# A change to a kernel

A Trainium2 kernel in raw Bass. Each change is traced through the code before it is run; then its result is given, and at the end why.

## The inputs

From the reference program:

~~~python
D_MODEL = 1024
BATCH = 1
SEQ = 512
DEPTH = 1
GRID_W = 64
CTX_LEN = 256
N_Q_HEADS = 8
N_KV_HEADS = 2
HEAD_DIM = 64
GROUP = N_Q_HEADS // N_KV_HEADS
ATTN_DIM = N_Q_HEADS * HEAD_DIM
KV_DIM = N_KV_HEADS * HEAD_DIM
CONV_DIM = D_MODEL - ATTN_DIM
MIX_DIM = ATTN_DIM + CONV_DIM
CONV_K = 3
OFF_K = ATTN_DIM
OFF_V = OFF_K + KV_DIM
OFF_B = OFF_V + KV_DIM
OFF_C = OFF_B + CONV_DIM
OFF_U = OFF_C + CONV_DIM
MIX_IN_DIM = OFF_U + CONV_DIM
D_FF = 2816
N_MOD = 9
ROPE_THETA = 10000.0
Q_BLOCK = 128
ATTN_SCALE = HEAD_DIM ** -0.5
EPS = 1e-6
D_MIX = D_MODEL
RET_HEADS = 4
RET_WIDTH = D_MIX // 2
RET_DK = RET_WIDTH // RET_HEADS
RET_DV = RET_WIDTH // RET_HEADS
GLA_HEADS = 4
GLA_WIDTH = D_MIX - RET_WIDTH
GLA_DV = GLA_WIDTH // GLA_HEADS
GLA_DK = GLA_DV // 2
GLA_RANK = 16
GLA_GATE_NORM = 16.0
CHUNK = 64
ROPE_BASE = 10000.0
N_KEYS = 128
N_EXPERTS = N_KEYS * N_KEYS
PEER_HEADS = 8
PEER_TOPK = 16
PEER_DQ = 256
PEER_BLOCK = 128
N_MOD_2 = 6
IN_COLS = sum(IN_SIZES)
def setup_inputs(seed=0):
    out = dict(first_inputs(seed))
    for name, value in second_inputs(seed + 1).items():
        if name != "x":
            out[name + "_2"] = value
    return out
def setup_inputs(seed=0):
    import zlib
    import numpy as np
    out = dict(_drawn_inputs(seed))
    spreads = {}
    factors = {'norm_ffn1': 4.836,
     'q_norm': 8.0,
     'k_norm': 8.0,
     'attn_out_norm': 3.888,
     'conv_out_norm': 3.896,
     'norm_ffn2': 5.283,
     'norm1_w_2': 5.11,
     'norm2_w_2': 4.561,
     'gla_gk_bias_f_2': 7.121,
     'gla_gk_bias_b_2': 7.716,
     'norm_f_w_2': 2.837}
    for name, (base, spread) in spreads.items():
        noise = np.random.default_rng([zlib.crc32(name.encode()), seed]).standard_normal(out[name].shape)
        drawn = base * np.exp(spread * noise) if base else spread * noise
        out[name] = __import__('jax').numpy.asarray(drawn.astype(out[name].dtype))
    for name, factor in factors.items():
        out[name] = (out[name] * factor).astype(out[name].dtype)
    return out
~~~

## The kernel

This version passes the check below. Parts that the changes do not touch are left out, as marked.

~~~python
from contextlib import ExitStack
import concourse.bass as bass
import numpy as np
from concourse import mybir
F32 = mybir.dt.float32
F32R = mybir.dt.float32r
U32 = mybir.dt.uint32
I32 = mybir.dt.int32
ALU = mybir.AluOpType
ACT = mybir.ActivationFunctionType
AX_X = mybir.AxisListType.X
ds = bass.ds
P = 128
D = 1024
KD = D // P
T = 512
C = 256
TC = T + C
HALF = TC // 2
FF = 2816
FT = FF // P
EPS = 1e-6
W_RING = 4
TILE = KD * P
SLOT = 4096
# ... lines 26 to 34 stand in the diff
CHUNK = 64
NCH = T // CHUNK
GATE_NORM = 16.0
PEER_H, PEER_K, N_KEYS = 8, 16, 128
SLOTS = PEER_H * PEER_K
RING = 8
CREDIT = 2
UNIT = {}
# ... lines 43 to 49 left out
    UNIT[_name] = _at
# ... lines 51 to 64 left out
TILE_FREE = [0] * W_RING + TILE_END[:-W_RING]
# ... lines 66 to 77 left out
N_BIAS = ADA_TILES + MOD_TILES
CONST = {}
# ... lines 80 to 86 stand in the diff
N_DX, N_DC = 896, 640
N_DIST = T + N_DC
# ... lines 89 to 93 left out
def constants():
    t = np.zeros((P, N_CONST), np.float32)
    def put(name, value):
        at, n = CONST[name]
        t[:, at:at + n] = value
    p = np.arange(P)
    put("ident", np.eye(P))
    put("ones", 1.0)
    put("blk64", (p[:, None] // 64 == p[None, :] // 64) / 64)
    pairs, halves = np.zeros((P, P)), np.zeros((P, P))
    pairs[p[0::2] + 1, p[0::2]], pairs[p[0::2], p[0::2] + 1] = -1.0, 1.0
    halves[p[:64] + 64, p[:64]], halves[p[:64], p[:64] + 64] = -1.0, 1.0
    put("swap_pairs", pairs)
    put("swap_halves", halves)
    for kv in range(KV_HEADS):
        put(f"dup{kv}", p[:, None] == kv * 64 + p[None, :] % 64)
    same = p[:, None] // CHUNK == p[None, :] // CHUNK
    put("causal_f", same & (p[:, None] <= p[None, :]))
    put("causal_b", same & (p[:, None] >= p[None, :]))
    reset = np.ones(TC)
# ... lines 114 to 119 stand in the diff
        put(f"mean{n}", 1.0 / n)
    tok, rope = np.arange(T), []
    for name, dim, place in (("pairs", HD, (p % 64) // 2), ("halves", 128, p % 64)):
        n = dim // 4
        inv = (np.float32(10000.0) ** (-np.arange(n, dtype=np.float32) / n)).astype(np.float32)
        ang = np.concatenate([(tok // 64).astype(np.float32)[:, None] * inv,
                              (tok % 64).astype(np.float32)[:, None] * inv], 1).T
# ... lines 127 to 132 stand in the diff
            return ctx.enter_context(nc.sbuf_tensor(name, [parts, cols], dt))
        def sb_split(name, cols):
# ... lines 135 to 138 left out
        def sem(name):
            return ctx.enter_context(nc.semaphore(name))
        acc = pb("acc", [P, 4, 512])
        mod_ps = pb("mod_ps", [P, 512])
        sums = pb("sums", [P, 2, 512])
        misc = pb("misc", [P, 512])
        cst = sb("cst", N_CONST)
# ... lines 146 to 148 left out
        modw = sb("modw", 2 * TILE)
        arena, arena_parts = sb_split("arena", 17148)
        vec = sb("vec", 256)
        cond = sb("cond", 32)
        mods = sb("mods", 2 * N_BIAS)
# ... lines 154 to 157 left out
        tmp = sb("tmp", TC)
        rows1, rows2 = tmp[:, 0:P], tmp[:, P:2 * P]
        logs = tmp
# ... lines 161 to 167 stand in the diff
        def v_(name, j=0, n=1):
            at = ROWS[name][0] + j
            return vec[:, at:at + n]
        ident, ones = c_("ident"), c_("ones")
# ... lines 172 to 176 left out
        hi512r, lo512r = (hid_parts[:, KD * TC * i:KD * TC * i + KD * T].rearrange("p (j t) -> p j t", j=KD) for i in range(2))
# ... lines 178 to 184 stand in the diff
        hgate = halfg[:, :].rearrange("p (n k c) -> p n k c", n=2, k=KD)
        sq = squares[:, :].rearrange("p (s t) -> p s t", s=2)
        def ar(at, *shape):
            n = int(np.prod(shape))
            v = arena[:, at:at + n]
            if len(shape) == 2:
                return v.rearrange("p (a b) -> p a b", a=shape[0])
            if len(shape) == 3:
                return v.rearrange("p (a b c) -> p a b c", a=shape[0], b=shape[1])
            return v
        def hi(at, *shape):
            n = int(np.prod(shape))
            v = hid[:, at:at + n]
            if len(shape) == 2:
                return v.rearrange("p (a b) -> p a b", a=shape[0])
# ... lines 200 to 207 stand in the diff
        sg = squares[:, 0:1024].rearrange("p (s t) -> p s t", s=2)
        qT, kT = ar(0, 4, T), ar(2048, TC)
        kdup, vtok = ar(2816, 2, TC), ar(4352, 6, P)
# ... lines 211 to 221 left out
        DX, DC = hi(3072, 2, N_DX), hi(4864, 2, N_DC)
# ... lines 223 to 246 left out
        stage = [pm(1232 + 16 * i, 16).bitcast(U32) for i in range(2)]
# ... lines 248 to 250 left out
        tok_loaded, tok2_loaded = sem("tok_loaded"), sem("tok2_loaded")
        const_loaded, vec_loaded = sem("const_loaded"), sem("vec_loaded")
        dist_loaded, keys_loaded = sem("dist_loaded"), sem("keys_loaded")
        w_loaded = [sem(f"w_loaded{i}") for i in range(W_RING)]
# ... lines 255 to 264 stand in the diff
        sq_ready, sq_used, rstd_ready = sem("sq_ready"), sem("sq_used"), sem("rstd_ready")
        h_scaled, h_ready, x1_ready = sem("h_scaled"), sem("h_ready"), sem("x1_ready")
        silu_ready = sem("silu_ready")
        dve_step, act_step = sem("dve_step"), sem("act_step")
        normed = sem("normed")
        copied = sem("copied")
        negmax_ready, exp_ready, prob_ready = sem("negmax_ready"), sem("exp_ready"), sem("prob_ready")
        probT_ready, probT_act, probT_dve = sem("probT_ready"), sem("probT_act"), sem("probT_dve")
        o_ready, o_copied = sem("o_ready"), sem("o_copied")
        mods_ready, conv_ready = sem("mods_ready"), sem("conv_ready")
        pairs_loaded, halves_loaded = sem("pairs_loaded"), sem("halves_loaded")
        decay_abs, decay_exp, la_ready, ln_ready = sem("decay_abs"), sem("decay_exp"), sem("la_ready"), sem("ln_ready")
        dist_arg, dist_exp, dist_done = sem("dist_arg"), sem("dist_exp"), sem("dist_done")
        gla_arg, gla_exp, gla_kd, gla_qk = sem("gla_arg"), sem("gla_exp"), sem("gla_kd"), sem("gla_qk")
        gla_states, gla_o = sem("gla_states"), sem("gla_o")
        rowsrc_ready, tile_read, tile_done = sem("rowsrc_ready"), sem("tile_read"), sem("tile_done")
        down_loaded = [sem(f"down_loaded{i}") for i in range(RING)]
        up_loaded = [sem(f"up_loaded{i}") for i in range(RING)]
# ... lines 283 to 292 left out
        def pairs(eng, steps, body, first=0):
            for s in range(first):
                body(s // 2, s % 2)
            if steps // 2 > first // 2:
                with eng.Fori(first // 2, steps // 2) as i:
                    for p in range(2):
                        body(i, p)
            if steps % 2:
                body(steps // 2, 0)
        def emptied(eng, u):
            eng.wait_ge(acc_free[u % 2], u // 2 + CREDIT)
        @block.tensor
        def _(pe):
            n = Tally()
            for p in range(2):
                pe.sem_inc(acc_free[p], 1)
# ... lines 309 to 311 left out
            def product(o, w, x, k, last):
                return nc.tensor.matmul(o, w, x, start=(k == 0), stop=(k == last))
            def stat(tiles, t, weights):
                for j in range(tiles):
# ... lines 316 to 321 left out
                    else:
                        for hf in range(2):
                            mm = product(sums[:, hf, 0:HALF], weights, sq[:, s, hf * HALF:(hf + 1) * HALF], j, tiles - 1)
# ... lines 325 to 336 stand in the diff
                nc.tensor.matmul(o, wh, low, start=False, stop=False)
                return nc.tensor.matmul(o, wl, high, start=False, stop=last)
# ... lines 339 to 349 left out
            nc.tensor.transpose(misc[:, 0:N_ROWS], rows1[0:N_ROWS, :], ident[0:N_ROWS, 0:N_ROWS])
            nc.tensor.transpose(misc[:, 128:128 + N_BIAS], rows2[0:N_BIAS, :],
# ... lines 352 to 368 stand in the diff
                        b = 2 * (u0 % 2)
                        pe.wait_ge(acc_free[u0 % 2], i * halves + (u0 // 2 + 1))
                        for m in range(2):
                            s = s0 + 2 * sub + m
                            if hf == 0:
                                pe.wait_ge(w_ready, i * 4 + (s + 1))
                            for k in range(KD):
                                if isinstance(i, int) and q == 0 and m == 0:
                                    pe.wait_ge(h_ready, h_before + k + 1)
# ... lines 378 to 394 stand in the diff
                    for hf in range(halves):
                        u0 = base + p * halves + hf
                        b = 2 * (u0 % 2)
                        pe.wait_ge(acc_free[u0 % 2], i * halves + (u0 // 2 + 1))
                        for f in range(FT):
# ... lines 400 to 411 stand in the diff
                for hf in range(halves):
                    for i, k in enumerate(order):
                        if arriving and hf == 0:
# ... lines 415 to 492 left out
            stat(4, T, c_("mean512"))
            for t in range(KD):
# ... lines 495 to 501 stand in the diff
                to_features(UNIT["tokens2"] + r, tok2[:, r, :])
            stat(KD, T, c_("mean1024"))
            stat(KD, TC, c_("mean1024"))
# ... lines 505 to 564 left out
            for d in range(2):
                base = UNIT[f"gla{d}"]
# ... lines 567 to 593 left out
                def gla_out(h):
                    emptied(pe, base + 5 + h)
                    for r in range(4):
                        nc.tensor.matmul(banks[h][:, r * P:(r + 1) * P], gv[:, r, h * P:(h + 1) * P],
                                         gP[:, h % 2, r * P:(r + 1) * P], start=(d == 0 and r == 0), stop=False,
                                         skip_group_check=True)
# ... lines 600 to 666 left out
                    nc.tensor.matmul(acc[:, b + hf, :], c_("zero"), cst[:, 0:512], start=True, stop=False, skip_group_check=True)
# ... lines 668 to 677 left out
                    mm = nc.tensor.matmul(acc[:, b + hf, :], c_("zero"), cst[:, 0:512], start=False, stop=True, skip_group_check=True)
                mm.then_inc(tile_done, 1)
        @block.scalar
        def _(act):
# ... lines 682 to 693 left out
            def halves(o):
# ... lines 695 to 709 left out
            def shift(norm, high, low, tile, t, stage):
                act.wait_ge(mods_ready, stage)
# ... lines 712 to 721 left out
            def ahead(s):
                s += W_RING
                if s < N_TILES:
# ... lines 725 to 762 stand in the diff
            for name in ("q_norm", "k_norm"):
                for hf in range(2):
                    at = ROWS[name][0]
                    act.dma_start(rows1[at:at + 1, hf * 64:(hf + 1) * 64], a[name]).then_inc(vec_loaded, 16)
            act.dma_start(rows2[0:ADA_TILES, :], flat(a["b_ada"]).rearrange("(r q) -> r q", q=P)).then_inc(vec_loaded, 16)
            act.dma_start(rows2[ADA_TILES:N_BIAS, :], flat(a["b_mod_2"]).rearrange("(r q) -> r q", q=P)).then_inc(vec_loaded, 16)
            act.dma_start(dec[:, 0:4], a["ret_decay_f_2"].to_broadcast([P, 4])).then_inc(vec_loaded, 16)
            act.dma_start(dec[:, 4:8], a["ret_decay_b_2"].to_broadcast([P, 4])).then_inc(vec_loaded, 16)
# ... lines 771 to 776 stand in the diff
                run(x_[:, :, r * P:(r + 1) * P], wide(b).rearrange("p (j t) -> p j t", j=KD), ACT.Copy).then_inc(acc_free[u % 2], 1)
            act.wait_ge(vec_ready, 1)
            for blk, pair in enumerate((("c", "c_ctx"), ("c_2", "c_ctx_2"))):
                for w, name in enumerate(pair):
                    run(cnd[:, blk, :, w], v_(name, 0, KD), ACT.Silu).then_inc(cond_ready, 1)
# ... lines 782 to 785 left out
            run(dec[:, 16:24], dec[:, 8:16], ACT.Exp, scale=-1.0).then_inc(decay_exp, 1)
# ... lines 787 to 796 stand in the diff
            shift(1, hi768r, lo768, 3 * KD, TC, 2)
            def take(name, t, o, func=ACT.Copy, cols=T):
# ... lines 799 to 831 left out
            for step in range(32 + 4):
# ... lines 833 to 847 left out
                if step >= 7 and (step - 7) % 4 == 0 or step == 35:
# ... lines 849 to 851 left out
                    run(mixT[rows, h // 2, :], misc[rows, :], ACT.Copy).then_inc(o_copied, 1)
# ... lines 853 to 862 left out
            def behind(name):
                s = TILE_OF[name]
                for j in range(KD - W_RING):
                    ahead(s + j)
# ... lines 867 to 873 stand in the diff
                emptied(act, UNIT["tokens2"])
                emptied(act, UNIT["tokens2"] + 1)
# ... lines 876 to 939 left out
            for d in range(2):
                base = UNIT[f"gla{d}"]
# ... lines 942 to 1012 left out
            for t in range(4):
                first = t * PEER_H
# ... lines 1015 to 1021 left out
        def _(dve):
# ... lines 1023 to 1031 left out
            def free(ins, u):
                ins.then_inc(acc_free[u % 2], 1)
            def wide(b, cols=1024):
                return acc[:, b:b + 2, :].rearrange("p a n -> p (a n)")[:, 0:cols]
            def halves(o):
# ... lines 1037 to 1040 left out
            def scale(norm, high, low, part, t, tile):
                kinds = ((0, 0, T), (1, T, TC))[:1 if t == T else 2]
                for j in range(KD + 1):
                    if j < KD:
                        for c, lo, up_to in kinds:
                            ins = V.scalar_tensor_tensor(low[:, j, lo:up_to], x_[:, j, lo:up_to], gain[:, norm, j, c:c + 1], rstd[:, lo:up_to],
                                                         ALU.mult, ALU.mult)
                        ins.then_inc(h_scaled, 1)
                    if j >= 1:
                        dve.wait_ge(h_high, 8 * norm + j)
                        for c, lo, up_to in kinds:
                            ins = V.scalar_tensor_tensor(part[:, j - 1, lo:up_to], low[:, j - 1, lo:up_to],
                                                         mod[:, tile + j - 1, c:c + 1], high[:, j - 1, lo:up_to], ALU.add, ALU.subtract)
                        ins.then_inc(h_ready, 1)
            def low_of(part, y, high, j, count):
# ... lines 1056 to 1065 stand in the diff
                for norm, name, tile in gain_of:
                    ins = V.scalar_tensor_tensor(gain[:, norm], mod[:, tile:tile + KD, :], 1.0,
                                                 v_(name, 0, KD).unsqueeze(2).to_broadcast([P, KD, 2]), ALU.add, ALU.mult)
                for ffn, tile in half_of:
# ... lines 1070 to 1108 stand in the diff
                        u0 = base + p * sides + hf
                        dve.wait_ge(acc_ready, i * 2 * sides + (u0 + 1))
                        at, b = 0, 2 * (u0 % 2)
                        parts = [(0, 0, T)] if sides == 1 else [(0, 0, HALF)] if hf == 0 else [(0, HALF, T), (1, T, TC)]
                        for kind, lo, hi_ in parts:
                            x1 = resid[:, ds(i * 2 * TC + (p * TC + lo), hi_ - lo)]
                            ins = V.scalar_tensor_tensor(x1, acc[:, b, at:at + hi_ - lo],
                                                         halfg[:, ds(i * 4 + (16 * ffn + 2 * p + kind), 1)], x1,
# ... lines 1117 to 1124 stand in the diff
                b = unit(u)
                free(V.tensor_copy(x_[:, :, r * P:(r + 1) * P], wide(b).rearrange("p (j t) -> p j t", j=KD)), u)
            dve.wait_ge(vec_turned, 1)
            V.tensor_copy(vec[:, 0:N_ROWS], misc[:, 0:N_ROWS])
            V.tensor_copy(vec[:, 128:128 + N_BIAS], misc[:, 128:128 + N_BIAS]).then_inc(vec_ready, 1)
# ... lines 1130 to 1135 stand in the diff
            dve.wait_ge(decay_exp, 1)
            z, s_, s2, series, least = (dec[:, 16 + 8 * i:24 + 8 * i] for i in range(5))
            link(V.tensor_scalar(s2, z, 2.0, None, ALU.add))
# ... lines 1139 to 1142 left out
            for odd in range(17, 1, -2):
                link(V.scalar_tensor_tensor(series, series, 1.0 / odd, s2, ALU.add, ALU.mult))
            link(V.scalar_tensor_tensor(series, series, 1.0, s_, ALU.add, ALU.mult))
            link(V.tensor_scalar(least, dec[:, 0:8], 0.0, None, ALU.min))
# ... lines 1147 to 1156 stand in the diff
            b = unit(u)
            free(V.tensor_copy(halves(sq[:, 0, :]), acc[:, b:b + 2, 0:HALF]), u)
# ... lines 1159 to 1165 left out
            for t in range(5):
                width, dst = (T, qT[:, t, :]) if t < 4 else (TC, kT)
# ... lines 1168 to 1193 left out
            for step in range(32 + 3):
# ... lines 1195 to 1206 left out
                if step >= 3:
# ... lines 1208 to 1211 left out
                    V.tensor_copy(probT[:, (u // 4) % 2, 3:6, (u % 4) * P:(u % 4 + 1) * P],
                                  sums[:, 1, 0:HALF].rearrange("p (r n) -> p r n", r=3)).then_inc(probT_dve, 1)
# ... lines 1214 to 1218 left out
            def gated_residual(name, gate_tile):
                for j in range(KD):
                    u = UNIT[name] + j
                    b = unit(u)
                    free(V.scalar_tensor_tensor(x_[:, j, 0:T], acc[:, b, :], mod[:, gate_tile + j, 0:1], x_[:, j, 0:T],
                                                ALU.mult, ALU.add), u)
# ... lines 1225 to 1231 stand in the diff
            for r in range(2):
# ... lines 1233 to 1261 left out
            def distances(h):
                x1 = DX[:, h % 2, :]
# ... lines 1264 to 1293 left out
            for d in range(2):
                base = UNIT[f"gla{d}"]
# ... lines 1296 to 1300 left out
                else:
                    link(ins)
                    for pr in range(2):
                        G4 = chunks(gG[:, pr, 0:T])
                        ins = V.tensor_tensor(chunks(gE[:, pr, 0:T]), G4[:, :, CHUNK - 1:CHUNK].to_broadcast([P, NCH, CHUNK]), G4, ALU.subtract)
                    link(ins)
                    for pr in range(2):
                        ins = V.tensor_tensor(gE[:, pr, 0:T], gE[:, pr, 0:T], la[:, d, pr, 0:T], ALU.add)
# ... lines 1309 to 1313 left out
                    V.scalar_tensor_tensor(gqz[:, h, :], gq[:, h // 2, :], c_("head_rows")[:, h % 2:h % 2 + 1], e[:, h // 2, 0:T],
                                           ALU.mult, ALU.mult).then_inc(gla_qk, 1)
# ... lines 1316 to 1319 left out
                for pr in range(2):
                    if d == 0:
                        G4 = chunks(gG[:, pr, 0:T])
                        V.tensor_tensor(chunks(gE[:, pr, 0:T]), G4[:, :, CHUNK - 1:CHUNK].to_broadcast([P, NCH, CHUNK]), G4, ALU.subtract)
                        ins = V.tensor_tensor(gE[:, pr, T:TC], gG[:, pr, TC - 1:TC].to_broadcast([P, C]), gG[:, pr, T:TC], ALU.subtract)
                    else:
                        ins = V.tensor_tensor(gE[:, pr, :], gG[:, pr, :], la[:, d, pr, :], ALU.subtract)
# ... lines 1327 to 1336 left out
                for pr in range(2):
                    u = base + 3 + pr
                    b = unit(u)
                    for i in range(NCH - 1):
                        c = order[i]
                        ins = V.scalar_tensor_tensor(gS[:, pr, order[i + 1], :], gS[:, pr, c, :], gla_decay[:, pr, c:c + 1],
# ... lines 1343 to 1379 left out
            def topk(i):
                done = [0]
                def step(ins):
                    done[0] += 1
                    ins.then_inc(topk_step, 1)
                    dve.wait_ge(topk_step, i * TOPK_STEPS + done[0])
                    dve.sem_inc(dve_go, 1)
# ... lines 1387 to 1415 left out
                for m in range(2):
                    half = pick[:, 16 * m:16 * m + 16, :]
                    ins = V.tensor_tensor(half, half, key_no[:, 16 * m:16 * m + 16].unsqueeze(1).to_broadcast([P, 16, 16]), ALU.mult)
# ... lines 1419 to 1434 left out
            def weights(i):
# ... lines 1436 to 1507 left out
        def _(sp):
            sp.sem_inc(tile_read, CREDIT)
            def features(w):
                return w.rearrange("(k p) n -> p k n", p=P)
            def tile_load(s, w, col, cols=P, free=None):
                if free is None:
                    free = TILE_FREE[s]
# ... lines 1515 to 1521 left out
            def ffn_in(name, w, halves):
                s0 = TILE_OF[name]
                def step(i):
                    for f in range(2):
                        for m in range(2):
                            s = s0 + 2 * f + m
                            free = TILE_FREE[s] if isinstance(i, int) else i * 2 * halves + (UNIT[name] + (f - 1) * halves)
                            tile_load(s, w, i * 256 + (f * P + m * FF), free=free)
                step(0)
                with sp.Fori(1, FT // 2) as i:
                    step(i)
            def ffn_out(name, w, units):
                def step(i, p):
                    it = i * 2 + p
                    if isinstance(i, int):
                        sp.wait_ge(acc_ready, UNIT[name])
                    else:
                        sp.wait_ge(acc_ready, it * units + (UNIT[name] - units))
                    for m in range(2):
                        f = slice(11 * m, 11 * m + 11)
                        sp.dma_start(Wf[:, p, f, :], w.rearrange("(f p) n -> p f n", p=P)[:, f, ds(it * P, P)]).then_inc(f_loaded[p], 16)
                pairs(sp, 8, step, first=2)
            for r in range(4):
                sp.dma_start(tok[:, r, :], a["x"][0][r * P:(r + 1) * P, :]).then_inc(tok_loaded, 16)
            for r in range(2):
                sp.dma_start(tok[:, 4 + r, :], a["ctx"][0][r * P:(r + 1) * P, :]).then_inc(tok_loaded, 16)
            for name in ("c", "c_ctx", "norm_ffn1", "norm_mix", "attn_out_norm", "conv_out_norm", "norm_ffn2",
                         "final_norm", "c_2", "c_ctx_2", "norm1_w_2", "norm2_w_2", "norm_f_w_2",
# ... lines 1550 to 1559 stand in the diff
            sp.wait_ge(acc_ready, UNIT["rope_q"])
            sp.dma_start(hid[:, 0:2 * T], a["rope"][:, 0:2 * T]).then_inc(pairs_loaded, 16)
            stage_load("mix_out", a["w_mix_out"][0])
            sp.wait_ge(acc_ready, UNIT["ffn2_in"])
            for r in range(2):
                sp.dma_start(tok2[:, r, :], a["ctx_2"][0][r * P:(r + 1) * P, :]).then_inc(tok2_loaded, 16)
# ... lines 1566 to 1568 left out
            sp.wait_ge(acc_ready, UNIT["rope_r"])
            sp.dma_start(hid[:, 1152:1152 + 2 * T], a["rope"][:, 2 * T:4 * T]).then_inc(halves_loaded, 16)
            sp.dma_start(dist, a["dist"]).then_inc(dist_loaded, 16)
            stage_load("w_out", a["w_out_2"][0])
            sp.wait_ge(acc_ready, UNIT["w_out"] + 1)
# ... lines 1574 to 1577 left out
            for t in range(4):
                sp.wait_ge(fin_ready, t + 1)
                sp.dma_start(out[0][t * P:(t + 1) * P, :], fin).then_inc(out_stored, 16)
            sp.wait_ge(out_stored, 4 * 16)
def kernel(**inputs):
    import concourse.bacc as bacc
# ... lines 1584 to 1590 stand in the diff
    out = nc.dram_tensor("out", (1, T, D), F32, kind="ExternalOutput").ap()
# ... lines 1592 to 1594 left out
~~~

## The check

Each version is built for the chip and then run in the instruction-level simulator with its race detector on. The run must end, and the outputs must be finite and agree with the reference within bounds. A version can fail by a data race, a semaphore race, a deadlock, NaN or inf, wrong values, a read of memory that it has not written, or a refusal by the build. The simulator fills memory that was never written with NaN and refuses most reads of bytes that still belong to an earlier tile. The race detector takes semaphore waits and drains, with what follows from them, as order. Queue order serves between TensorE's matmuls and transposes, except in the row-tile case below; on another engine it does not order a compute instruction's write after an earlier compute instruction's read, whatever the distance. It also counts as data races, when nothing orders them, two engines on one PSUM bank and 32-partition quadrant, reads included; two matmuls from different row tiles of one tiling mode into one bank and quadrant; and two Pool instructions in which different Q7 cores both read or both write the same 16 partitions, the cores being counted from each operand's start partition. A wait on an engine's compute instruction covers its earlier compute instructions. Most reads of SBUF or PSUM bytes last written under another tensor's name are refused, padding included.

## Change 1, to the kernel above

~~~diff
--- before.py
+++ after.py
@@ -26,9 +26,13 @@
 FIRST_MODS = 2 * KD
 ADA_TILES = 9 * KD
 MOD_TILES = 6 * KD
-ADA_LATER, MOD_PER_SLOT = ADA_TILES - FIRST_MODS, (5, 4)
-MOD_LOOPS = ((0, 2, 2), (2, 5, 1))
-N_LATER = ADA_LATER + MOD_TILES
+MOD_COLS = 4 * P
+ADA_GROUPS, MOD_GROUPS = ADA_TILES * P // MOD_COLS, MOD_TILES * P // MOD_COLS
+N_GROUPS = ADA_GROUPS + MOD_GROUPS
+FIRST_GROUPS = FIRST_MODS * P // MOD_COLS
+FIRST_HALVES = 2 * FIRST_GROUPS
+ADA_STEPS = (ADA_GROUPS - FIRST_GROUPS) // 2
+OUT_HALVES = FIRST_HALVES + 2 * FT
 HEADS, KV_HEADS, HD = 8, 2, 64
 RET_SCALE = 128 ** -0.5
 GLA_SCALE = 64 ** -0.5
@@ -80,7 +84,7 @@
 _at = 0
 for _name, _n in (("ident", P), ("ones", P), ("blk64", P), ("swap_pairs", P), ("swap_halves", P),
                   ("dup0", P), ("dup1", P), ("causal_f", P), ("causal_b", P), ("chunk_reset", TC),
-                  ("head_rows", 2), ("iota16", 16), ("eps", 1), ("zero", P), ("mean1024", P), ("mean512", P), ("mean128", P)):
+                  ("head_rows", 2), ("sel", 2), ("iota16", 16), ("eps", 1), ("zero", P), ("mean1024", P), ("mean512", P), ("mean128", P)):
     CONST[_name] = (_at, _n)
     _at += _n
 N_CONST = _at
@@ -114,6 +118,7 @@
     reset[0:T:CHUNK], reset[T] = 0.0, 0.0
     put("chunk_reset", reset[None, :])
     put("head_rows", np.stack([p < 64, p >= 64], 1) * GLA_SCALE)
+    put("sel", np.stack([p % 32 == 0, p % 32 == 1], 1))
     put("iota16", np.arange(16)[None, :])
     put("eps", EPS)
     for n in (1024, 512, 128):
@@ -127,6 +132,12 @@
         rope += [np.cos(ang)[place], np.sin(ang)[place]]
     dist = np.arange(N_DIST)[None, :] - 384 - p[:, None]
     return {"const": t, "dist": dist.astype(np.float32), "rope": np.concatenate(rope, 1).astype(np.float32)}
+def grouped(inputs):
+    out = {}
+    for name in ("w_ada", "w_mod_2"):
+        w = np.asarray(inputs[name])
+        out[name] = w.reshape(KD, P, -1, MOD_COLS).transpose(2, 1, 0, 3).reshape(-1, P, KD * MOD_COLS)
+    return out
 def build(nc, a, out):
     with ExitStack() as ctx:
         def sb(name, cols, dt=F32, parts=P):
@@ -161,7 +172,7 @@
         dec = sb("dec", 80)
         gkup = sb("gkup", 2 * 256, parts=32)
         small = sb("small", 24)
-        partials = sb("partials", 2 * 2 * P)
+        modrows = sb("modrows", MOD_COLS)
         def c_(name, parts=P):
             at, n = CONST[name]
             return cst[0:parts, at:at + n]
@@ -178,7 +189,7 @@
         Wlor, Whir = (wring_parts[:, SLOT * i:SLOT * (i + 1)].rearrange("p (s k n) -> p s k n", s=W_RING, k=KD) for i in range(2))
         mix_hir, mixTr, y_hir, yTr = (arena_parts[:, at:at + KD * T].rearrange("p (j t) -> p j t", j=KD) for at in (0, 11272, 4096, 0))
         Wf = wring[:, :].rearrange("p (s n) -> p s n", s=2)[:, :, 0:FT * P].rearrange("p s (f n) -> p s f n", f=FT)
-        Mw = modw[:, 0:2048].rearrange("p (s k n) -> p s k n", s=2, k=KD)
+        Mw = modw[:, 0:2048].rearrange("p (k n) -> p k n", k=4)
         cnd = cond[:, :].rearrange("p (b k c) -> p b k c", b=2, k=KD)
         mod = mods[:, :].rearrange("p (t c) -> p t c", c=2)
         gain = gains[:, :].rearrange("p (n k c) -> p n k c", n=5, k=KD)
@@ -200,8 +211,7 @@
             if len(shape) == 3:
                 return v.rearrange("p (a b c) -> p a b c", a=shape[0], b=shape[1])
             return v
-        Mfirst = [hi(2048 * i, KD, 256) for i in range(6)] + [ar(6144 + 2048 * i, KD, 256) for i in range(2)]
-        partial = partials[:, :].rearrange("p (s c n) -> p s c n", s=2, c=2)
+        Mfirst = [hi(2048 * i, 4, MOD_COLS) for i in range(6)] + [ar(6144 + 2048 * i, 4, MOD_COLS) for i in range(2)]
         tok = ar(0, 6, D)
         tok2 = ar(11264, 2, D)
         ff768, ff512 = ar(0, FT, TC), ar(0, FT, T)
@@ -255,10 +265,10 @@
         w_high, w_ready = sem("w_high"), sem("w_ready")
         f_loaded = [sem(f"f_loaded{i}") for i in range(2)]
         h_high, y_high, y_ready = sem("h_high"), sem("y_high"), sem("y_ready")
-        mod_loaded = [sem(f"mod_loaded{i}") for i in range(2)]
-        first_loaded = [sem(f"first_loaded{i}") for i in range(8)]
-        first_used, mod_step, pool_go = sem("first_used"), sem("mod_step"), sem("pool_go")
-        partial_ready, partial_used = sem("partial_ready"), sem("partial_used")
+        mod_loaded = sem("mod_loaded")
+        first_loaded = [sem(f"first_loaded{i}") for i in range(FIRST_HALVES)]
+        pool_go = sem("pool_go")
+        mod_half_done, modrows_ready, mod_turned = sem("mod_half_done"), sem("modrows_ready"), sem("mod_turned")
         acc_ready = sem("acc_ready")
         acc_free = [sem(f"acc_free{i}") for i in range(2)]
         rows_zeroed, vec_turned, vec_ready, cond_ready = sem("rows_zeroed"), sem("vec_turned"), sem("vec_ready"), sem("cond_ready")
@@ -325,12 +335,26 @@
                     mm.then_inc(sq_used, 1)
                     n.sq += 1
                 n.job += 1
-            def mod_sum(p, m, column, conds=2):
-                pe.wait_ge(partial_ready, m + 1)
-                n_cols = 2 // conds
-                for c in range(conds):
-                    mm = nc.tensor.matmul(mod_ps[:, ds(column + c, n_cols)], partial[:, p, c, :], ones[:, 0:n_cols], start=True, stop=True)
-                mm.then_inc(partial_used, 1)
+            def mod_half(o, weights, blk, half):
+                for j in range(4):
+                    mm = nc.tensor.matmul(o[32 * j:32 * j + 2, :], cnd[:, blk, 4 * half + j, :], weights[:, j, :],
+                                          start=(half == 0), stop=(half == 1), skip_group_check=True)
+                mm.then_inc(mod_half_done, 1)
+            def mod_turn(group):
+                pe.wait_ge(modrows_ready, group + 1)
+                for t in range(4):
+                    mm = nc.tensor.matmul(mod_ps[:, ds(group * 8 + 2 * t, 2)], modrows[:, t * P:(t + 1) * P], c_("sel"), start=True, stop=True)
+                mm.then_inc(mod_turned, 1)
+            def mod_later(half, group, blk, landed, first=False, stage=0):
+                if stage:
+                    pe.wait_ge(mods_ready, stage)
+                if half == 0:
+                    if first:
+                        pe.wait_ge(modrows_ready, group)
+                    else:
+                        mod_turn(group - 1)
+                pe.wait_ge(mod_loaded, landed)
+                mod_half(misc, Mw, blk, half)
             def split_product(o, s, k, cols, high, low, first, last):
                 wh, wl = Whir[:, s, k, 0:cols], Wlor[:, s, k, 0:cols]
                 nc.tensor.matmul(o, wh, high, start=first, stop=False)
@@ -352,17 +376,22 @@
                                 ident[0:N_BIAS, 0:N_BIAS]).then_inc(vec_turned, 1)
             stat(KD, TC, c_("mean1024"))
             pe.wait_ge(cond_ready, 4)
-            for i in range(8):
-                pe.wait_ge(first_loaded[i], 16)
-                for t in range(2):
-                    for k in range(KD):
-                        mm = product(mod_ps[:, 4 * i + 2 * t:4 * i + 2 * t + 2], Mfirst[i][:, k, t * P:(t + 1) * P], cnd[:, 0, k, :], k, KD - 1)
-                mm.then_inc(first_used, 1)
-            def ffn_in(name, width, halves, first, per, count, h_before):
+            emptied(pe, UNIT["tokens"] + 4)
+            emptied(pe, UNIT["tokens"] + 5)
+            for bank in (misc[:, :], *(acc[:, g, :] for g in range(FIRST_GROUPS))):
+                nc.tensor.matmul(bank, c_("zero"), cst[:, 0:512], start=True, stop=True)
+            for group in range(FIRST_GROUPS):
+                for half in range(2):
+                    pe.wait_ge(first_loaded[2 * group + half], 16)
+                    mod_half(acc[:, group, :], Mfirst[2 * group + half], 0, half)
+                if group:
+                    mod_turn(group - 1)
+            mod_turn(FIRST_GROUPS - 1)
+            def ffn_in(name, width, halves, h_before, mods=False):
                 units = 2 * halves
                 high, low = (hi768r, lo768r) if halves == 2 else (hi512r, lo512r)
                 base, s0 = UNIT[name], TILE_OF[name]
-                def step(i, odd, conds):
+                def step(i, blk):
                     for q in range(units):
                         sub, hf = q // halves, q % halves
                         u0 = base + q
@@ -378,17 +407,17 @@
                                 at = slice(hf * width, (hf + 1) * width)
                                 mm = split_product(acc[:, b + m, 0:width], s % W_RING, k, P, high[:, k, at], low[:, k, at], k == 0, k == KD - 1)
                         mm.then_inc(acc_ready, 1)
-                        for tile in range(q * per // units, (q + 1) * per // units):
-                            m = i * per + (first + tile)
-                            mod_sum((first + tile + odd * per) % 2, m, m * 2 + 2 * FIRST_MODS, conds)
-                step(0, 0, 2)
-                for start, stop, conds in MOD_LOOPS:
-                    with pe.Fori(start, stop) as j:
-                        for odd in (1, 2):
-                            step(j * 2 + odd, odd, conds)
-                for m in range(first + 11 * per, first + count):
-                    mod_sum(m % 2, m, m * 2 + 2 * FIRST_MODS, 1)
-            def ffn_out(name, width, halves, ff, uses):
+                        if mods:
+                            mod_later(q % 2, i * 2 + (FIRST_GROUPS + q // 2), blk, i * 64 + 16 * (q + 1), isinstance(i, int) and q == 0, 1 if isinstance(i, int) else 0)
+                step(0, 0)
+                if mods:
+                    for start, stop, blk in ((1, ADA_STEPS, 0), (ADA_STEPS, FT // 2, 1)):
+                        with pe.Fori(start, stop) as i:
+                            step(i, blk)
+                else:
+                    with pe.Fori(1, FT // 2) as i:
+                        step(i, 0)
+            def ffn_out(name, width, halves, ff, uses, mods=False):
                 base = UNIT[name]
                 def step(i, p):
                     pe.wait_ge(f_loaded[p], i * 32 + (uses * 128 + 32))
@@ -400,12 +429,15 @@
                             mm = product(acc[:, b, 0:width], Wf[:, p, f, :],
                                          ff[:, f, hf * width:(hf + 1) * width], f, FT - 1)
                         mm.then_inc(acc_ready, 1)
+                    if mods:
+                        mod_later(p, i + OUT_HALVES // 2, 1, i * 32 + 16 * (2 * FT + p + 1), stage=2 if isinstance(i, int) else 0)
                 emptied(pe, base - 1)
                 emptied(pe, base - 2)
-                pairs(pe, 8, step)
-            ffn_in("ffn1_in", HALF, 2, 0, MOD_PER_SLOT[0], ADA_LATER, 0)
-            ffn_out("ffn1_out", HALF, 2, ff768, 0)
+                pairs(pe, 8, step, first=2 * mods)
+            ffn_in("ffn1_in", HALF, 2, 0, mods=True)
+            ffn_out("ffn1_out", HALF, 2, ff768, 0, mods=True)
             stat(KD, TC, c_("mean1024"))
+            mod_turn(N_GROUPS - 1)
             def feature_tile(u, s, high, low, width=T, halves=1, cols=P, arriving=None, order=range(KD)):
                 b = begin(u)
                 pe.wait_ge(w_ready, s + 1)
@@ -495,7 +527,7 @@
                 feature_tile(UNIT["mix_out"] + t, TILE_OF["mix_out"] + t, mix_hir, mixTr,
                              arriving=(y_ready, 0) if t == 0 else None, order=(4, 5, 6, 7, 0, 1, 2, 3))
             stat(KD, T, c_("mean1024"))
-            ffn_in("ffn2_in", T, 1, ADA_LATER, MOD_PER_SLOT[1], MOD_TILES, 16)
+            ffn_in("ffn2_in", T, 1, 16)
             ffn_out("ffn2_out", T, 1, ff512, 1)
             pe.wait_ge(tok2_loaded, 32)
             for r in range(2):
@@ -725,38 +757,41 @@
                     high_part(s)
             def high_of(dst, src, j):
                 run(dst[:, j, :], src[:, j, :], ACT.Copy).then_inc(y_high, 1)
-            def mod_load(p, m, ahead_in):
-                w, number0 = ahead_in
-                act.wait_ge(partial_ready, m + 1)
-                act.dma_start(Mw[:, p, :, :], w.rearrange("(k p) n -> p k n", p=P)[:, :, ds(m * P + (2 - number0) * P, P)]
-                              ).then_inc(mod_loaded[p], 16)
-            def silus(name, width, halves, first, per, count):
+            def mod_load(w, group, half, done):
+                if done is not None:
+                    act.wait_ge(mod_half_done, done)
+                act.dma_start(Mw, w.rearrange("g p (h k n) -> g p h k n", h=2, k=4)[ds(group, 1), :, half, :, :].rearrange("g p k n -> (g p) k n")
+                              ).then_inc(mod_loaded, 16)
+            def silus(name, width, halves, mods=False):
                 base, s0, units = UNIT[name], TILE_OF[name], 2 * halves
-                def source(m):
-                    return (a["w_ada"][0], -FIRST_MODS) if m + 2 < ADA_LATER else (a["w_mod_2"][0], ADA_LATER)
-                def step(i, odd):
+                def step(i, w=None):
                     for q in range(units):
-                        for tile in range(q * per // units, (q + 1) * per // units):
-                            m = i * per + (first + tile)
-                            if not isinstance(m, int):
-                                mod_load((first + tile + odd * per) % 2, m, source(first))
-                            elif m + 2 < N_LATER:
-                                mod_load(m % 2, m, source(m))
                         u0 = base + q
                         act.wait_ge(acc_ready, i * units + (u0 + 1))
                         run(sg[:, u0 % 2, 0:width], acc[:, 2 * (u0 % 2), 0:width], ACT.Silu).then_inc(silu_ready, 1)
                         if q % halves == halves - 1 and not (isinstance(i, int) and i == FT // 2 - 1):
                             for m in range(2):
                                 high_part(s0 + W_RING + 2 * (q // halves) + m, i)
-                step(0, 0)
-                with act.Fori(0, 4) as j:
-                    for odd in (1, 2):
-                        step(j * 2 + odd, odd)
-                for i in (9, 10):
-                    step(i, i)
-                for m in range(first + 11 * per, first + count):
-                    if m + 2 < N_LATER:
-                        mod_load(m % 2, m, source(m))
+                        if mods:
+                            group, source = i * 2 + (FIRST_GROUPS + (q + 1) // 2), w
+                            if isinstance(i, int):
+                                source = a["w_ada"] if group < ADA_GROUPS else a["w_mod_2"]
+                            if source is a["w_mod_2"]:
+                                group = group - ADA_GROUPS
+                            mod_load(source, group, (q + 1) % 2, i * units + (FIRST_HALVES + q + 1))
+                if not mods:
+                    step(0)
+                    with act.Fori(1, FT // 2 - 1) as i:
+                        step(i)
+                    step(FT // 2 - 1)
+                    return
+                step(0)
+                with act.Fori(1, ADA_STEPS - 1) as i:
+                    step(i, a["w_ada"])
+                step(ADA_STEPS - 1)
+                with act.Fori(ADA_STEPS, FT // 2 - 1) as i:
+                    step(i, a["w_mod_2"])
+                step(FT // 2 - 1)
             act.dma_start(cst[:, :], a["const"]).then_inc(const_loaded, 16)
             at, rows = ROWS["conv_w"]
             act.dma_start(rows1[at:at + rows, :], a["conv_w"].rearrange("l k (j q) -> (l k j) q", q=P)).then_inc(vec_loaded, 16)
@@ -771,6 +806,7 @@
             act.wait_ge(rows_zeroed, 1)
             act.dma_start(gkup[0:16, 0:256], a["gla_gk_up_f_2"][0]).then_inc(vec_loaded, 16)
             act.dma_start(gkup[16:32, 256:512], a["gla_gk_up_b_2"][0]).then_inc(vec_loaded, 16)
+            mod_load(a["w_ada"], FIRST_GROUPS, 0, None)
             for r in range(1, 6, 2):
                 u = UNIT["tokens"] + r
                 b = unit(u)
@@ -787,10 +823,13 @@
             for s in range(W_RING):
                 high_part(s)
             shift(0, hi768r, lo768, 0, TC, 1)
-            silus("ffn1_in", HALF, 2, 0, MOD_PER_SLOT[0], ADA_LATER)
+            silus("ffn1_in", HALF, 2, mods=True)
             def updated(name, j, units):
                 for q in range(units):
                     emptied(act, UNIT[name] + units * j + q)
+                if name == "ffn1_out" and j < KD - 1:
+                    half = OUT_HALVES + j + 1
+                    mod_load(a["w_mod_2"], half // 2 - ADA_GROUPS, half % 2, half)
                 return x_[:, j, :] if units == 2 else x_[:, j, 0:T]
             s0 = TILE_OF["mix_in"]
             stat(KD, TC, lambda j: updated("ffn1_out", j, 2), meanwhile=range(s0, s0 + W_RING))
@@ -867,7 +906,7 @@
                 stat(KD, T, lambda j: updated(name, j, 1), meanwhile=range(s + KD, s + KD + W_RING))
             behind("mix_out")
             shift(2, hi512r, lo512, 6 * KD, T, 2)
-            silus("ffn2_in", T, 1, ADA_LATER, MOD_PER_SLOT[1], MOD_TILES)
+            silus("ffn2_in", T, 1)
             stat(KD, T, lambda j: updated("ffn2_out", j, 1))
             def renormed(j):
                 act.wait_ge(x1_ready, j + 1)
@@ -1056,10 +1095,7 @@
                 dve.wait_ge(y_high, count)
                 V.tensor_tensor(part[:, j, :], y[:, j, :], high[:, j, :], ALU.subtract).then_inc(y_ready, 1)
             def modulation(stage, first, last, gain_of, half_of):
-                if stage == 1:
-                    dve.wait_ge(first_used, 8)
-                else:
-                    dve.wait_ge(partial_used, CREDIT + last - FIRST_MODS)
+                dve.wait_ge(mod_turned, last // 4)
                 link(V.tensor_tensor(mod[:, first:last, :],
                                      mod_ps[:, 2 * first:2 * last].rearrange("p (t c) -> p t c", c=2),
                                      vec[:, 128 + first:128 + last].unsqueeze(2).to_broadcast([P, last - first, 2]), ALU.add))
@@ -1070,39 +1106,24 @@
                     ins = V.tensor_scalar(hgate[:, ffn], mod[:, tile:tile + KD, :], 0.5, None, ALU.mult)
                 ins.then_inc(mods_ready, 1)
                 dve.wait_ge(mods_ready, stage)
-            def mod_products(p, m, uses, blk, conds=2):
-                dve.wait_ge(partial_used, m + 1)
-                dve.wait_ge(mod_loaded[p], uses * 16)
-                for k in range(KD):
-                    if k:
-                        dve.wait_ge(mod_step, m * (KD - 1) + k)
-                    for c in range(conds):
-                        sum_, w, x1 = partial[:, p, c, :], Mw[:, p, k, :], cnd[:, blk, k, c:c + 1]
-                        if k == 0:
-                            ins = V.tensor_scalar(sum_, w, x1, None, ALU.mult)
-                        else:
-                            ins = V.scalar_tensor_tensor(sum_, w, x1, sum_, ALU.mult, ALU.add)
-                    ins.then_inc(mod_step if k < KD - 1 else partial_ready, 1)
-            def swiglu(name, width, sides, done, blk, first, per, count):
+            def mod_rows(source, group):
+                dve.wait_ge(mod_half_done, group * 2 + 2)
+                V.tensor_copy(modrows[:, :], source).then_inc(modrows_ready, 1)
+            def swiglu(name, width, sides, done, mods=False):
                 units, base = 2 * sides, UNIT[name]
-                def step(j, odd, conds):
+                def step(i):
                     for q in range(units):
-                        u0 = base + odd * units + q
+                        u0 = base + q
                         sub, hf = q // sides, q % sides
-                        for tile in range(q * per // units, (q + 1) * per // units):
-                            n0 = odd * per + first + tile
-                            mod_products(n0 % 2, j * (2 * per) + n0, j * per + (n0 // 2 + 1), blk, conds)
-                        dve.wait_ge(silu_ready, j * 2 * units + (done + odd * units + q + 1))
-                        free(V.tensor_tensor(arena[:, ds(j * 4 * width * sides + ((2 * odd + sub) * sides + hf) * width, width)],
+                        dve.wait_ge(silu_ready, i * units + (done + q + 1))
+                        free(V.tensor_tensor(arena[:, ds(i * 2 * width * sides + (sub * sides + hf) * width, width)],
                                              sg[:, u0 % 2, 0:width], acc[:, 2 * (u0 % 2) + 1, 0:width], ALU.mult), u0)
-                step(0, 0, 2)
-                for start, stop, conds in MOD_LOOPS:
-                    with dve.Fori(start, stop) as j:
-                        for odd in (1, 2):
-                            step(j, odd, conds)
-                for m in range(first + 11 * per, first + count):
-                    mod_products(m % 2, m, m // 2 + 1, blk, 1)
-            def residual(name, sides, ffn):
+                        if mods and q % 2 == 1:
+                            mod_rows(misc[:, :], i * 2 + (FIRST_GROUPS + q // 2))
+                step(0)
+                with dve.Fori(1, FT // 2) as i:
+                    step(i)
+            def residual(name, sides, ffn, mods=False):
                 base = UNIT[name]
                 def step(i, p):
                     for hf in range(sides):
@@ -1117,8 +1138,9 @@
                                                          ALU.mult, ALU.add)
                             at += hi_ - lo
                         free(ins, u0)
+                    if mods and p == 1:
+                        mod_rows(misc[:, :], i + OUT_HALVES // 2)
                 pairs(dve, KD, step)
-            dve.sem_inc(partial_used, CREDIT)
             V.memset(gkup[:, :], 0.0).then_inc(rows_zeroed, 1)
             for r in range(0, 6, 2):
                 u = UNIT["tokens"] + r
@@ -1130,6 +1152,10 @@
             dve.wait_ge(vec_ready, 1)
             dve.wait_ge(vec_loaded, 16 * N_VEC_DMAS)
             V.scalar_tensor_tensor(dec[:, 8:16], dec[:, 0:8], -1.0, dec[:, 0:8], ALU.mult, ALU.max).then_inc(decay_abs, 1)
+            for group in range(FIRST_GROUPS):
+                if group:
+                    dve.wait_ge(mod_turned, group)
+                mod_rows(acc[:, group, :], group)
             stat()
             modulation(1, 0, FIRST_MODS, [(0, "norm_ffn1", KD)], [])
             scale(0, hi768r, lo768, lo768r, TC, 0)
@@ -1147,10 +1173,10 @@
             link(V.scalar_tensor_tensor(dec[:, 8:16], series, -2.0, least, ALU.mult, ALU.add))
             V.tensor_scalar(dec[:, 16:20], dec[:, 12:16], -1.0, None, ALU.mult)
             link(V.tensor_scalar(dec[:, 20:24], dec[:, 12:16], 640.0 + P, None, ALU.mult))
-            swiglu("ffn1_in", HALF, 2, 0, 0, 0, MOD_PER_SLOT[0], ADA_LATER)
+            swiglu("ffn1_in", HALF, 2, 0, mods=True)
             modulation(2, FIRST_MODS, ADA_TILES, [(1, "norm_mix", 4 * KD), (2, "norm_ffn2", 7 * KD)],
                        [(0, 2 * KD), (1, 8 * KD)])
-            residual("ffn1_out", 2, 0)
+            residual("ffn1_out", 2, 0, mods=True)
             stat()
             scale(1, hi768r, lo768, lo768r, TC, 3 * KD)
             u = UNIT["v"]
@@ -1225,7 +1251,7 @@
             gated_residual("mix_out", 5 * KD)
             stat()
             scale(2, hi512r, lo512, lo512r, T, 6 * KD)
-            swiglu("ffn2_in", T, 1, 44, 1, ADA_LATER, MOD_PER_SLOT[1], MOD_TILES)
+            swiglu("ffn2_in", T, 1, 44)
             blk2 = ADA_TILES
             modulation(3, blk2, N_BIAS, [(3, "norm1_w_2", blk2 + KD), (4, "norm2_w_2", blk2 + 4 * KD)], [])
             residual("ffn2_out", 1, 1)
@@ -1550,10 +1576,9 @@
                          "gla_gk_bias_f_2", "gla_gk_bias_b_2"):
                 at, rows = ROWS[name]
                 sp.dma_start(rows1[at:at + rows, :], flat(a[name]).rearrange("(r q) -> r q", q=P)).then_inc(vec_loaded, 16)
-            for i in range(8):
-                sp.dma_start(Mfirst[i], features(a["w_ada"][0])[:, :, i * 256:(i + 1) * 256]).then_inc(first_loaded[i], 16)
-            for m in range(2):
-                sp.dma_start(Mw[:, m, :, :], features(a["w_ada"][0])[:, :, ds((FIRST_MODS + m) * P, P)]).then_inc(mod_loaded[m], 16)
+            for half in range(FIRST_HALVES):
+                sp.dma_start(Mfirst[half], a["w_ada"][half // 2].rearrange("p (h k n) -> p h k n", h=2, k=4)[:, half % 2, :, :]
+                             ).then_inc(first_loaded[half], 16)
             ffn_in("ffn1_in", a["w_ffn1_in"][0], 2)
             ffn_out("ffn1_out", a["w_ffn1_out"][0], 2)
             stage_load("mix_in", a["w_mix_in"][0])
@@ -1584,7 +1609,7 @@
     from concourse.bass_utils import run_bass_kernel_spmd
     nc = bacc.Bacc("TRN2", target_bir_lowering=False, num_devices=1)
     arrays, aps = {}, {}
-    for name, value in {**inputs, **constants()}.items():
+    for name, value in {**inputs, **constants(), **grouped(inputs)}.items():
         value = np.ascontiguousarray(value)
         arrays[f"in_{name}"] = value
         aps[name] = nc.dram_tensor(f"in_{name}", value.shape, mybir.dt.from_np(value.dtype), kind="ExternalInput").ap()
~~~

### Trace

1. The hunks, in diff order.
- Constants: `MOD_COLS` = 512, `ADA_GROUPS` = 18, `MOD_GROUPS` = 12, `N_GROUPS` = 30, `FIRST_GROUPS` = 4, `FIRST_HALVES` = 8, `ADA_STEPS` = 7, `OUT_HALVES` = 52. `cst` gains `sel`, two columns.
- `grouped` repacks `w_ada` and `w_mod_2` as [group, P, 8*512].
- `partials` becomes `modrows`; `Mw` and `Mfirst` become [P, 4, 512].
- Semaphores: one `mod_loaded`, eight `first_loaded`, and new `mod_half_done`, `modrows_ready`, `mod_turned`.
- PE: `mod_half`, `mod_turn`, `mod_later`; zeroing of `misc` and four `acc` banks; calls in `ffn_in` and `ffn_out`.
- ACT: `mod_load` in `silus` and in `updated`.
- DVE: `mod_rows` replaces the multiply chain.
- SP: eight loads of `Mfirst`. The host adds `grouped(inputs)`.

2. Layout. `w.reshape(KD, P, -1, 512).transpose(2, 1, 0, 3)` gives [g, p, k, n]. Half h of a group holds k = 4h to 4h+3, 2048 elements, the size of `Mw`. `mod_half` pairs `cnd[:, blk, 4 * half + j, :]` with `weights[:, j, :]`, so the k values match. `sel` adds partitions 0, 32, 64, 96 into column 0 and 1, 33, 65, 97 into column 1. `mod_turn(g)` writes columns 8g to 8g+7, and group 29 ends at column 239, inside the bank. The values agree with tile number 4g+t.

3. Accumulation in one bank: does one column tile's start clear another's sum? Outputs start at partitions 0, 32, 64 and 96 with M = 2. The Trainium skill's PSUM page says that `first_mm` clears the bank only on the quadrants written, so each j has its own quadrant. Half 1 has start False and adds to half 0. The unwritten partitions that `mod_rows` copies were zeroed by full-width matmuls into `misc` and `acc[:, 0..3]`, so they are written and finite. All four matmuls use the full 128 rows, so no two row tiles meet.

4. Early phase. Before zeroing `acc`, PE executes `emptied` for tokens+4 and tokens+5: both need 2+2 = 4, which is the initial 1 plus three frees. Before zeroing `misc`, `cond_ready` 4 follows ACT's `vec_ready` wait, hence DVE's copies. DVE copies group g at `mod_half_done` 2g+2; for g above 0 it first waits for `mod_turned` g, so `modrows` is not overwritten while being read. `mod_turn(3)` needs `modrows_ready` 4, so the first ffn unit cannot overwrite an `acc` bank still being copied. `Mfirst` is released through `mod_turned` 4, modulation 1 and `mods_ready` 1 before ACT's shift. Closed.

5. Loads in ffn1_in. The initial load is half 8. ACT at i=0, q=0 loads group 4, half 1 with done 9. At i=0, q=3 it loads group 6, half 0 with done 12. At i=6, q=3 group is 18, so `w_mod_2` group 0. At i=7, q=0 group is 18-18 = 0, half 1. At i=10, q=3 group is 26, half 0, with done 52. PE expects 16 at i=0, q=0 and 704 at i=10, q=3, being 44 loads. Each load waits until the previous half is consumed, so only one is in flight and the shared semaphore is unambiguous. At i=0, q=0 PE finishes half 8, ACT loads half 9, and PE takes it after unit 1. No cycle here.

6. Do `misc` or `mod_ps` meet two engines? `mod_turn(g)` waits for DVE's copy before half 0 of g+1 writes `misc`. Modulation 2 reads `mod_ps` after DVE has seen half 51 done, which follows `mod_turn(24)` on PE. The next turn, 25, is behind `stage=2`, the wait for `mods_ready` 2. Ordered.

7. ffn1_out on PE. `pairs(pe, 8, step, first=2)` calls `mod_later(p, ...)` eight times, for halves 52 to 59. Each executes `pe.wait_ge(mod_loaded, landed)`: 720 for half 52, 736 for half 53, 752 for 54, 768 for 55, 784 for 56, and 832 for 59. Half 52 was issued by `silus`. The others come from ACT's `updated`: for j = 0 to 6, `half = OUT_HALVES + j + 1`, that is 53 to 59.

8. Can ACT reach j = 6 while PE is still in ffn1_out? `updated` is called from `stat(KD, TC, lambda j: updated("ffn1_out", j, 2), ...)`, which supplies the source of each tile's square. The squares go to `sq = squares[:, :].rearrange("p (s t) -> p s t", s=2)`: two slots. PE reads them in its own `stat`, where `mm.then_inc(sq_used, 1)` releases a slot. On PE the order is `ffn_out("ffn1_out", HALF, 2, ff768, 0, mods=True)`, then `stat(KD, TC, c_("mean1024"))`. No release for this statistic can happen until PE has passed all eight `mod_later` calls.

9. By hand. j=0: DVE frees units 0 and 1, ACT passes `mod_half_done` 53, issues half 53, and fills a slot. j=1: half 54 is issued and the other slot is filled. j=2: slot reuse needs a `sq_used` from PE's coming `stat`. The body of ACT's `stat` is left out, so whether `updated(2)` runs before or after that wait is not visible. If after, the last load is 54 and PE stops at 768. If before, half 55 is issued and PE stops at 784 for half 56. Either way PE waits for ACT's load, and ACT waits for PE's `stat`.

10. Is there another source? The only printed loads after half 52 are those in `updated`, and `meanwhile=` names weight tiles of `mix_in`. Skipping the slot wait would let ACT overwrite squares unread by PE; `sq_used` exists for that. In the old code nothing in PE's ffn1_out depended on ACT's statistic, so blocking at the third square was harmless. DVE then also stops, at `acc_ready` for later units or in `mod_rows`.

11. Weighing. Layout, accumulation, bank use and the ffn1_in handshake close. The output-phase loads form a cycle between PE and ACT over two square slots, on every schedule. The remaining doubt is ACT's hidden `stat` body and the builder's acceptance of fp32 column tiles. The forecast is a hang in ffn1_out.

Verdict before the run: it deadlocks (chance of passing: 8 in 100).

### Result

The version deadlocked.

~~~text
DeadlockException: Deadlock detected!
simulate(): machine quiescent with 23 timeline(s) still parked — deadlock:
  Core 0: PE waits for ACT, ACT waits for PE.
  The program has branches, so an instruction said to be still to come may never run.
  Core 0: PE is stuck at I-1337 (Matmult, kernel.py:340): mod_loaded (Sem117) is 752 and must be >= 768. ACT I-6285 (DMACopy, kernel.py:763) would add 16, but comes 2 instructions after I-6283, where ACT is stuck; 4 more instructions would add to it.
  Core 0: ACT is stuck at I-6283 (EventSemaphore, just before kernel.py:763): sq_used (Sem138) is 8 and must be >= 9. PE I-1346 (Matmult, kernel.py:323) would add 1, but comes 8 instructions after I-1337, where PE is stuck; 60 more instructions would add to it.
  Core 0: DVE is stuck at I-8197 (TensorCopy, kernel.py:1111): mod_half_done (Sem127
~~~

## Trying a fix

Steps 8 and 9 found this fault, and step 9's "after" branch occurred. PE's mod_loaded stands at 752, with half 54 landed. Half 55 would bring 768, but ACT's third square awaits sq_used 9, due only from PE's later stat. The loads must precede that statistic.

~~~diff
--- before.py
+++ after.py
@@ -828,9 +828,8 @@
                 for q in range(units):
                     emptied(act, UNIT[name] + units * j + q)
-                if name == "ffn1_out" and j < KD - 1:
-                    half = OUT_HALVES + j + 1
-                    mod_load(a["w_mod_2"], half // 2 - ADA_GROUPS, half % 2, half)
                 return x_[:, j, :] if units == 2 else x_[:, j, 0:T]
             s0 = TILE_OF["mix_in"]
+            for half in range(OUT_HALVES + 1, 2 * N_GROUPS):
+                mod_load(a["w_mod_2"], half // 2 - ADA_GROUPS, half % 2, half)
             stat(KD, TC, lambda j: updated("ffn1_out", j, 2), meanwhile=range(s0, s0 + W_RING))
             shift(1, hi768r, lo768, 3 * KD, TC, 2)
~~~

ACT now issues halves 53 to 59 before its statistic, waiting only for `mod_half_done` 53 to 59. PE reaches these through loads, DVE's residual and DVE's `mod_rows`, none of which needs a square. Seven loads still end at 832. The first squares start later, but their printed consumers follow ffn1_out on PE. The main risk is a race or wrong value in later stages that the hang kept from running. Chance of passing: 87 in 100.

The patched version passed the check.

The run confirms the cure in the simulator; the patched version was not run on a chip. It reorders ACT's stream rather than quieting a check. The try's sentence that the loads must precede the statistic is too strict: what matters is that no load waits behind a square slot that PE frees only after ffn1_out. The patch gives up most of the overlap of the statistic's early squares with ffn1_out: the first now follows `mod_half_done` 59, which PE reaches after its seventh pair of units. SP, whose `ffn_out` follows the same tiles, is another possible place for the loads, untested.

## Why change 1 failed

Each engine's stream passes its waits in order, as the code sets them out, so two waits on two engines, each of which can be met only from beyond the other, are never met. Before the change, PE's ffn1_out waited for no load that ACT issues from its statistic. The Trainium skill's debugging page names unsatisfiable semaphore waits as a cause of hangs, so a chip would hang too (not run).

The trace in hindsight. The real cause was reached. Steps 8 and 9 decided it, and they hold. Step 9 left two branches open because ACT's `stat` body is left out; the message picks the one in which the slot wait comes before the load. Step 11's doubt about the builder accepting the fp32 column tiles is settled: the failing version was built and simulated, and the patched version passed with the same tiles. No second fault showed behind the hang.

To carry over. When loads, or any other work that an engine waits for, are issued from inside another engine's buffered loop, list what frees that loop's slots and check whether the consumer reaches those releases only after the work it is waiting for.
